# Hybrid attention block with compressed, selected and windowed branches and gated merge

A Trainium2 kernel in Tile, and a series of changes to it. Each change is traced through the code, then its result is given.

The kernel normalises and modulates `x`, projects it to queries, keys, values and gates, runs attention per unit and row block, and merges the branches into the output. Most projections split a float32 operand into a high and a low `F32R` part and accumulate three TensorE products in one PSUM bank; the eight banks are shared out as tags `s` (3), `pt` (2), `pv` (1) and `pj` (2). SBUF pools are stacked: `pro` and `vw` serve the prologue, then `kq`, `c1` and `at` take over their space. Data dependencies and slot releases order the engines, while `chain` and `after` add edges that fix issue order, such as the ScalarE chain `act` and the VectorE chain `dve`.

## The inputs

The reference program's inputs, by name, type and shape:

~~~text
x: float32 [1, 1024, 1024]
c: float32 [1, 1024]
w_ada: float32 [1, 1024, 3072]
b_ada: float32 [1, 3072]
g_pre: float32 [1, 1024]
g_post: float32 [1, 1024]
w_in: float32 [1, 1024, 5144]
pe_cmp_k: float32 [1, 32, 64]
pe_cmp_v: float32 [1, 32, 64]
w_cmp_k1: float32 [1, 2048, 256]
w_cmp_k2: float32 [1, 256, 64]
w_cmp_v1: float32 [1, 2048, 256]
w_cmp_v2: float32 [1, 256, 64]
w_o_nsa: float32 [1, 512, 1024]
w_o_swa: float32 [1, 512, 1024]
w_out: float32 [1, 1024, 1024]
sinks: float32 [1, 8]
~~~

## The kernel

This version passes the check below. Parts that the changes do not touch are left out, as marked.

~~~python
from contextlib import ExitStack
import concourse.bass as bass
import concourse.tile as tile
from concourse import mybir
from concourse.masks import make_identity
F32 = mybir.dt.float32
F32R = mybir.dt.float32r
AF = mybir.ActivationFunctionType
ALU = mybir.AluOpType
PSUM = bass.MemoryType.PSUM
DRAM = bass.MemoryType.DRAM
P = 128
D = 1024
S = 1024
HS = 512
KC = D // P
NT = S // P
EPS = 1e-6
LATE = (0.1, 0.1, 0.2, 0.6)
WARM = 30
WARM_2 = 8
KEEP = 2
WBUFS = 6
AHEAD = 3
PRIO = 1500
BIGF = 3.0e38
ADA_N = [8, 0, 9, 1, 10, 12, 14]
OFF_QA, OFF_KC, OFF_VC, OFF_KS, OFF_VS, OFF_KW, OFF_VW = 0, 512, 640, 768, 896, 1024, 1152
OFF_GN, OFF_ZA, OFF_QB, OFF_KB, OFF_VB, OFF_ZB, OFF_MG = 1280, 1304, 1816, 2328, 2456, 2584, 3096
def w_blocks():
    names, cols = [], []
    def add(name, pieces):
        names.append(name)
        cols.append(pieces)
# ... lines 35 to 52 left out
W_NAMES, W_COLS = w_blocks()
MERGE = [f"MB{m}" for m in range(8)] + [f"MA{m}" for m in range(8)]
SPILL = MERGE[KEEP:]
W_IDX = {n: i for i, n in enumerate(W_NAMES)}
def hybrid_kernel(tc, io, out):
    nc = tc.nc
    es = ExitStack()
    main = es.enter_context(tc.tile_pool(name="main", bufs=1))
    wp = es.enter_context(tc.tile_pool(name="wp", bufs=2))
    sm = es.enter_context(tc.tile_pool(name="sm", bufs=1, side="right"))
    dram = es.enter_context(tc.tile_pool(name="dram", bufs=1, space=DRAM))
    ps = es.enter_context(tc.tile_pool(name="ps", bufs=1, space=PSUM))
    BANKS = {"s": 3, "pt": 2, "pv": 1, "pj": 2}
    def bank(tag):
        return ps.tile([P, 512], F32, tag=tag, name=f"b_{tag}", bufs=BANKS[tag])
    last = {}
    def chain(tag, ins):
        if tag in last and last[tag].ins.engine == ins.ins.engine:
            tc.add_manual_dep(
                ins.ins, last[tag].ins.name,
                mybir.DependencyInfo(mybir.DependencyClass.NoSync, mybir.DependencyReason.DATA), reason=tag)
        last[tag] = ins
# ... lines 75 to 77 left out
    def mark(ins, columns):
        marks.append((done[0], ins))
        done[0] += columns / 2400
    def held(at):
        return next((ins for d, ins in reversed(marks) if d <= at), marks[0][1])
    def after(ins, other):
        tc.add_manual_dep(
            ins.ins, other.ins.name,
            mybir.DependencyInfo(mybir.DependencyClass.NoSync, mybir.DependencyReason.DATA), reason="pace")
    cyc = [0]
    def anybank():
        order = ["s", "pt", "pj", "s", "pv", "pt", "s", "pj"]
        cyc[0] += 1
        return bank(order[cyc[0] % 8])
    main.tile([P, 96], F32, name="pad")
    ident = main.tile([P, P], F32, name="ident")
    make_identity(nc, ident)
    ones = main.tile([P, P], F32, name="ones")
    nc.vector.memset(ones, 1.0)
    neg1 = sm.tile([P, 1], F32, name="neg1")
    nc.vector.memset(neg1, -0.5)
    smalls = sm.tile([P, 72], F32, name="smalls")
# ... lines 100 to 102 left out
    nsink = sm.tile([P, 8], F32, name="nsink")
    nc.vector.tensor_scalar(nsink, smalls[:, 40:48], -1.0, None, ALU.mult)
    cvalid = smalls[:, 48:49]
    c_col = smalls[:, 50:66].rearrange("p (k two) -> p k two", two=2)
    mod = sm.tile([P, 24], F32, name="mod")
    amod = sm.tile([P, 8], F32, name="amod")
    gates = sm.tile([P, NT, 3, 2, 4], F32, name="gates")
    hh = [[main.tile([P, HS], F32R, name=f"hh{k}", tag=f"hh{k}_{n}") for n in range(2)] for k in range(KC)]
    hl = [[main.tile([P, HS], F32R, name=f"hl{k}", tag=f"hl{k}_{n}") for n in range(2)] for k in range(KC)]
    o_dram = [dram.tile([P, S], F32, name=f"od{k}", tag=f"od{k}") for k in range(8)]
    KH = KC // 2
    def raw_half(src, shape=(P, KH, P)):
        raw = wp.tile(shape, F32, name="wraw", tag="wraw", bufs=3)
        chain("wraw", nc.sync.dma_start(raw, src))
        return raw, shape
    def split_half(raw, shape, low=None):
        wh = wp.tile(shape, F32R, name="wh", tag="wh", bufs=WBUFS)
        wl = wp.tile(shape, F32R, name="wl", tag="wl", bufs=WBUFS)
        if low is None and hold[0] is None:
            ins = nc.vector.tensor_copy(wh, raw)
            after(ins, last["dve"])
        else:
            ins = nc.scalar.copy(wh, raw)
        chain("wh", ins)
        if low is None:
            chain("wl", nc.gpsimd.tensor_tensor(wl, raw, wh.bitcast(F32), ALU.subtract))
        else:
            act(ins)
            low.append(lambda: chain("wl", dve(nc.vector.tensor_tensor(wl, raw, wh.bitcast(F32), ALU.subtract))))
        return wh, wl
    def load_half(src, shape=(P, KH, P), low=None):
        return split_half(*raw_half(src, shape), low=low)
    def load_block_raw(name):
        src = io["w_blk"][W_IDX[name]]
        return [raw_half(src[:, KH * j : KH * j + KH, :]) for j in range(2)]
    def load_block(name, low=None):
        return [split_half(*raw, low=low) for raw in load_block_raw(name)]
    def proj_half(w, half, get):
        t = get()
        for kc in range(KC):
            wh, wl = (x[:, kc % KH, :] for x in w[kc // KH])
            ins = nc.tensor.matmul(t, lhsT=wh, rhs=hh[kc][half], start=(kc == 0), stop=False)
            if kc == 0:
                chain("pj", ins)
                if hold[0] is not None:
                    after(ins, hold[0])
            nc.tensor.matmul(t, lhsT=wh, rhs=hl[kc][half], start=False, stop=False)
            nc.tensor.matmul(t, lhsT=wl, rhs=hh[kc][half], start=False, stop=(kc == KC - 1))
        return t
    attn_es = ExitStack()
    vp = attn_es.enter_context(tc.tile_pool(name="vp", bufs=1))
    V = [vp.tile([P, 6, 2, 64], F32R, name=f"V{i}", tag=f"V{i}") for i in range(NT)]
    kc2 = vp.tile([P, 2, 2, 64], F32R, name="kc2")
    vc2 = vp.tile([P, 2, 2, 64], F32R, name="vc2")
    def v_products(half, k, i, t, w):
        sl = slice(i * P, i * P + P)
        wh, wl = w
        return [
            lambda: nc.tensor.matmul(t[:, :408], lhsT=hh[k][half][:, sl], rhs=wh, start=(k == 0), stop=False),
            lambda: nc.tensor.matmul(t[:, :408], lhsT=hh[k][half][:, sl], rhs=wl, start=False, stop=False),
            lambda: nc.tensor.matmul(t[:, :408], lhsT=hl[k][half][:, sl], rhs=wh, start=False, stop=(k == KC - 1))]
    def f_products(k, j, t, w):
        wh, wl = (x[:, j * P : j * P + P] for x in w)
        return [
            lambda: nc.tensor.matmul(t, lhsT=wh, rhs=hh[k][0], start=(k == 0), stop=False),
            lambda: nc.tensor.matmul(t, lhsT=wl, rhs=hh[k][0], start=False, stop=False),
            lambda: nc.tensor.matmul(t, lhsT=wh, rhs=hl[k][0], start=False, stop=(k == KC - 1))]
    def in_turn(products, between=()):
        for n in range(3):
            if n == 2:
                for f in between:
                    f()
            for fs in products:
                ins = fs[n]()
                if n == 0:
                    chain("kout", ins)
    def dve(ins):
        chain("dve", ins)
        return ins
    def act(ins):
        chain("act", ins)
        return ins
    def v_out(i, t):
        tv = t[:, :384].rearrange("p (h d) -> p h d", h=6)
        high = nc.scalar.copy(V[i][:, :, 0, :], tv)
        low = nc.vector.tensor_tensor(V[i][:, :, 1, :], tv, V[i][:, :, 0, :].bitcast(F32), ALU.subtract)
        if i < 4:
            act(high)
            dve(low)
        else:
            waiting.append((high, low))
        ge = sm.tile([P, 24], F32, name="ge", tag="ge", bufs=2)
        nc.scalar.activation(ge, t[:, 384:408], AF.Exp, scale=-1.0)
        nc.vector.tensor_scalar(ge, ge, 2.0, 2.0, ALU.mult, ALU.add)
        nc.vector.reciprocal(gates[:, i].rearrange("p b g r -> p (b g r)"), ge)
    vw_all = {}
    waiting = []
    vw_es = ExitStack()
    vw_pool = vw_es.enter_context(tc.tile_pool(name="vw", bufs=1, side="right", reuse_waits="tile"))
    with tc.tile_pool(name="pro", bufs=1, reuse_waits="tile") as pro:
        def load(tile, src):
            chain("ld", nc.sync.dma_start(tile, src))
            return tile
        def new_wa():
            return pro.tile([P, D], F32, name="wa", tag="wa", bufs=8)
        def ada(blk, wa):
            dve(nc.vector.tensor_tensor_reduce(
                out=wa, in0=wa, in1=cb, scale=1.0, scalar=smalls[:, 8 + blk : 9 + blk],
                op0=ALU.mult, op1=ALU.add, accum_out=mod[:, blk : blk + 1]))
        def ada_products(blk, wn, t):
            for k in range(KC):
                chain("kout", nc.tensor.matmul(
                    t[:, 2 * blk : 2 * blk + 2], lhsT=wn[:, k * P : k * P + P], rhs=c_col[:, k, :],
                    start=(k == 0), stop=(k == KC - 1)))
        def ada_out(blk, t):
            dve(nc.vector.tensor_tensor(
                mod[:, blk : blk + 1], t[:, 2 * blk : 2 * blk + 1], smalls[:, 8 + blk : 9 + blk], ALU.add))
        def first_high(k, raw):
            wv = vw_pool.tile([P, 408], F32R, name="wvh", tag=f"wvh{k}")
            wf = wp.tile([P, 384], F32R, name="wh", tag="wh", bufs=WBUFS)
            act(nc.scalar.copy(wv, raw[:, :408]))
            chain("wh", act(nc.scalar.copy(wf, raw[:, 408:])))
            return wv, wf
        def first_low(k, raw, high):
            wv = vw_pool.tile([P, 408], F32R, name="wvl", tag=f"wvl{k}")
            wf = wp.tile([P, 384], F32R, name="wl", tag="wl", bufs=WBUFS)
            dve(nc.vector.tensor_tensor(wv, raw[:, :408], high[0].bitcast(F32), ALU.subtract))
            ins = dve(nc.vector.tensor_tensor(wf, raw[:, 408:], high[1].bitcast(F32), ALU.subtract))
            chain("wl", ins)
            return wv, wf
        def keep_warm(n):
            for _ in range(n):
                chain("kout", nc.tensor.matmul(spare[:, 128:256], lhsT=ones, rhs=ones, start=True, stop=True))
        def unit(xh, k, rstd):
            dve(nc.vector.scalar_tensor_tensor(xh, xh, g_pre[:, k : k + 1], rstd, ALU.mult, ALU.mult))
        def adapt_high(half, k, xh):
            sc, sh = mod[:, 8 + k : 9 + k], mod[:, k : k + 1]
            act(nc.scalar.activation(hh[k][half], xh, AF.Identity, bias=sh, scale=sc))
            act(nc.scalar.activation(xh, xh, AF.Identity, bias=sh, scale=sc))
        def adapt_low(half, k, xh):
            dve(nc.vector.tensor_tensor(hl[k][half], xh, hh[k][half].bitcast(F32), ALU.subtract))
        eps = sm.tile([P, 1], F32, name="eps")
        nc.vector.memset(eps, EPS)
        def spread_rows(sums, products):
            ms = sm.tile([P, 4], F32, name="ms", tag="ms", bufs=2)
            act(nc.scalar.activation(ms, sums, AF.Sqrt, scale=1.0 / D, bias=eps))
            dve(nc.vector.reciprocal(ms, ms))
            dg = pro.tile([P, 4, P], F32, name="dgr", tag="dgr", bufs=1)
            dve(nc.vector.tensor_tensor(
                dg, ident.unsqueeze(1).broadcast_to([P, 4, P]), ms.unsqueeze(2).broadcast_to([P, 4, P]), ALU.mult))
            t = bank("pv")
            products(lambda: chain("kout", nc.tensor.matmul(
                t, lhsT=ones, rhs=dg.rearrange("p i t -> p (i t)"), start=True, stop=True)))
            return t
        was = [new_wa() for _ in range(8)]
        raws = [pro.tile([P, 408 + 384], F32, name="wfr", tag="wfr", bufs=2) for _ in range(2)]
        vb = [bank(b) for b in ("s", "s", "s", "pt")]
        fb = [bank(b) for b in ("pj", "pj", "pt")]
        spare = fb[2]
        with tc.high_priority():
            keep_warm(WARM)
            total = bank("pv")
            xs = []
            for k in range(KC):
                xh = pro.tile([P, HS], F32, name="xh", tag="xh", bufs=10)
                xs.append(load(xh, io["xT"][k * P : k * P + P, :HS]))
                sq = pro.tile([P, HS], F32, name="sq", tag="sq", bufs=2)
                act(nc.scalar.activation(sq, xh, AF.Square))
                for i in range(4):
                    chain("kout", nc.tensor.matmul(
                        total[:, 2 * i : 2 * i + 2], lhsT=sq[:, i * P : i * P + P], rhs=ones[:, 0:2],
                        start=(k == 0 and i == 0), stop=(k == KC - 1 and i == 3)))
                keep_warm(4)
            nc.vector.tensor_scalar(b_sc, b_sc, 1.0, None, ALU.add)
            rstd = spread_rows(total[:, :8].rearrange("p (i two) -> p i two", two=2)[:, :, 0],
                               lambda f: (keep_warm(6), f()))
        n_wa = [0]
        def load_ada(blk):
            wa = was[n_wa[0]] if n_wa[0] < 8 else new_wa()
            n_wa[0] += 1
            if blk in ADA_N:
                return load(wa.rearrange("p (k t) -> p k t", k=KC), io["w_adaN"][ADA_N.index(blk)]), wa
            return load(wa, io["w_adaT"][blk * P : blk * P + P, :]), wa
        def load_first(k):
            raw = raws[k] if k < 2 else pro.tile([P, 408 + 384], F32, name="wfr", tag="wfr", bufs=2)
            return load(raw, io["w_first"][k])
        def loads(k):
            res = load_ada(8 + k)[1], load_ada(k)[1]
            return *res, load_first(k)
        ss1 = sm.tile([P, 4], F32, name="ss1")
        raw = load_first(0)
        ld = load_ada(8)[1], load_ada(0)[1], raw
        cb = load(pro.tile([P, D], F32, name="cb"), io["c"].partition_broadcast(P))
        ada_t = spare
        for j, blk in enumerate((8, 0)):
            ada_products(blk, ld[j], ada_t)
        keep_warm(WARM_2)
        t = pro.tile([P, HS], F32, name="rstd", tag="rstd", bufs=1)
        wh = first_high(0, ld[2])
        act(nc.scalar.copy(t, rstd))
        unit(xs[0], 0, rstd)
        rstd = t
        for blk in (8, 0):
            ada_out(blk, ada_t)
        ada_t = bank("pv")
        xs1 = []
        for k in range(KC):
            nxt = loads(k + 1) if k + 1 < KC else None
            adapt_high(0, k, xs[k])
            wl = first_low(k, ld[2], wh)
            vw = vw_all[k] = wh[0], wl[0]
            fw = wh[1], wl[1]
            if nxt:
                wh = first_high(k + 1, nxt[2])
                unit(xs[k + 1], k + 1, rstd)
            adapt_low(0, k, xs[k])
            between = []
            blks = [(b, wa) for b, wa in zip((8 + k + 1, k + 1), nxt)] if nxt else []
            for blk, wa in blks:
                if blk in ADA_N:
                    between.append(lambda blk=blk, wa=wa, t=ada_t: ada_products(blk, wa, t))
            prods = [v_products(0, k, i, vb[i], vw) for i in range(4)] + [f_products(k, j, fb[j], fw) for j in range(3)]
            in_turn(prods, between)
            for blk, wa in sorted(blks, key=lambda b: b[0] not in ADA_N):
                if blk in ADA_N:
                    ada_out(blk, ada_t)
                else:
                    ada(blk, wa)
            if k == KC - 2:
                t = spread_rows(ss1, lambda f: f())
                lows = []
                last["wraw"] = last["ld"]
                wk = load_block("KCR", lows)
                last["ld"] = last["wraw"]
            ld = nxt
            if k in (3, 4):
                for i in ((0, 1), (2, 3))[k - 3]:
                    xn = load(new_wa(), io["x"][HS + i * P : HS + i * P + P, :])
                    n_wa[0] += 1
                    act(nc.scalar.activation(xn, xn, AF.Square, accum_out=ss1[:, i : i + 1]))
        rstd = pro.tile([P, HS], F32, name="rstd", tag="rstd", bufs=1)
        act(nc.scalar.copy(rstd, t))
        for k in range(KC):
            xh = pro.tile([P, HS], F32, name="xh", tag="xh", bufs=10)
            xs1.append(load(xh, io["xT"][k * P : k * P + P, HS:]))
            if k == 3:
                last["wraw"] = last["ld"]
                raws = load_block_raw("VCR")
                last["ld"] = last["wraw"]
        last["wraw"] = last["ld"]
        for f in lows:
            f()
        unit(xs1[0], 0, rstd)
        unit(xs1[1], 1, rstd)
        v_out(3, vb[3])
        adapt_high(1, 0, xs1[0])
        lows = []
        wv = [split_half(*raw, low=lows) for raw in raws]
        for f in lows:
            f()
        adapt_low(1, 0, xs1[0])
        tk = proj_half(wk, 0, lambda: bank("pv"))
        tv = proj_half(wv, 0, lambda: bank("pt"))
        for k in range(1, KC):
            adapt_high(1, k, xs1[k])
            if k < 4:
                v_out(k - 1, vb[k - 1])
            if k + 1 < KC:
                unit(xs1[k + 1], k + 1, rstd)
            adapt_low(1, k, xs1[k])
        nc.vector.tensor_scalar(
            gates[:, 0, 0].rearrange("p g r -> p (g r)"), gates[:, 0, 0].rearrange("p g r -> p (g r)"),
            cvalid, None, ALU.mult)
    kq = attn_es.enter_context(tc.tile_pool(name="kq", bufs=1, reuse_waits="tile"))
    Q = {}
    K = {}
    def q_block(mixer, g, p, half, w, t=None, act=lambda i: i, dve=lambda i: i):
        if t is None:
            t = proj_half(w, half, lambda: bank("pj"))
        for r in range(2):
            h = 4 * g + 2 * p + r
            qs = -(2.0 ** (h + 1)) / 8.0
            q = kq.tile([P, HS], F32R, name="q", tag="q", bufs=8)
            src = t[64 * r : 64 * r + 64, :]
            hi, lo = q[64 * r : 64 * r + 64, :], q[64 - 64 * r : 128 - 64 * r, :]
            chain("q", act(nc.scalar.mul(hi, src, qs)))
            dve(nc.vector.scalar_tensor_tensor(lo, src, qs, hi.bitcast(F32), ALU.mult, ALU.subtract))
            Q[(mixer, h, half)] = q
    def k_block(keys, half, w, t=None, act=lambda i: i, dve=lambda i: i):
        if t is None:
            t = proj_half(w, half, lambda: bank("pj"))
        for r in range(2):
            src = t[64 * r : 64 * r + 64, :]
            pre, tag, bufs = (P, "kts", 6) if keys[r][0] == "slc" else (0, "kt", 8)
            khp = kq.tile([P, pre + HS], F32R, name="kh", tag=tag, bufs=bufs)
            klp = kq.tile([P, pre + HS], F32R, name="kl", tag=tag, bufs=bufs)
            kh, kl = khp[:, pre:], klp[:, pre:]
            hi, lo = kh[64 * r : 64 * r + 64, :], kl[64 * r : 64 * r + 64, :]
            chain(tag, act(nc.scalar.copy(hi, src)))
            if pre:
                nc.vector.tensor_copy(khp[:, pre - 64 : pre], kc2[:, 0, keys[r][1], :].bitcast(F32))
                nc.vector.tensor_copy(klp[:, pre - 64 : pre], kc2[:, 1, keys[r][1], :].bitcast(F32))
            dve(nc.vector.tensor_tensor(lo, src, hi.bitcast(F32), ALU.subtract))
            o0, o1 = 64 - 64 * r, 128 - 64 * r
            dve(nc.vector.tensor_copy(kh[o0:o1, :], hi.bitcast(F32)))
            dve(nc.vector.tensor_copy(kl[o0:o1, :], lo.bitcast(F32)))
            K[(keys[r], half)] = (khp, klp)
    def q_fills(mixer, g, half):
        return [lambda p=p: q_block(mixer, g, p, half, load_block(f"Q{mixer}{g}{p}")) for p in range(2)]
    def k_fills(mixer, g, half):
        if mixer == "B":
            return [lambda: k_block([("swa", 0), ("swa", 1)], half, load_block("KB"))]
        return [lambda: k_block([("slc", g), ("win", g)], half, load_block(f"KA{g}"))]
    def z_block(name, half, w):
        t = proj_half(w, half, lambda: bank("pj"))
        if half == 0:
            spilled[name] = dram.tile([P, S], F32, name=f"sp_{name}", tag=f"sp_{name}")
        sp = kq.tile([P, HS], F32, name="sp", tag="sp", bufs=1)
        nc.scalar.activation(sp, t, AF.Tanh, scale=0.5)
        nc.vector.scalar_tensor_tensor(sp, sp, 1.0, t, ALU.add, ALU.mult)
        nc.sync.dma_start(spilled[name][:, half * HS : half * HS + HS], sp)
    def z_fills(mixer, g):
        res = []
        for p in range(2):
            def block(name=f"Z{mixer}{2 * g + p}"):
                w = load_block(name)
                for half in range(2):
                    z_block(name, half, w)
            res.append(block)
        return res
    def z_halves(names):
        for name in names:
            w = load_block(name)
            for half in range(2):
                z_block(name, half, w)
                yield
    spilled = {}
    k_block([("swa", 0), ("swa", 1)], 0, None, fb[0], act, dve)
    q_block("B", 0, 0, 0, None, fb[1], act, dve)
    q_block("B", 0, 1, 0, None, fb[2], act, dve)
    vb = [bank("s") for _ in range(3)]
    for k in range(KC):
        in_turn([v_products(1, k, i, vb[i], vw_all[k]) for i in range(3)])
    for i in range(3):
        v_out(4 + i, vb[i])
    t = bank("s")
    for k in range(KC):
        in_turn([v_products(1, k, 3, t, vw_all[k])])
    v_out(7, t)
    for high, low in waiting:
        after(high, last["act"])
        after(low, last["dve"])
    vw_es.close()
    with tc.tile_pool(name="c1", bufs=1, reuse_waits="tile") as c1:
        flats = []
        raws = [c1.tile([P, S], F32, name="craw", tag="craw", bufs=2) for _ in range(2)]
        for raw, t in zip(raws, (tk, tv)):
            nc.scalar.copy(raw[:, :HS], t)
        for raw, w in zip(raws, (wk, wv)):
            nc.scalar.copy(raw[:, HS:], proj_half(w, 1, lambda: bank("pj")))
        def blocks_of(side):
            raw = raws[side]
            pe = sm.tile([P, 2, 16], F32, name="pe", tag="pe", bufs=2)
            nc.scalar.dma_start(pe, io["peT"][side])
            flat = c1.tile([P, 16, P], F32, name="flat", tag="flat", bufs=1)
            nc.gpsimd.memset(flat[:, :, 126:], 0.0)
            for g in range(2):
                rg = raw[64 * g : 64 * g + 64, :].rearrange("p (b l) -> p l b", l=16)
                for j in range(2):
                    nc.vector.tensor_tensor(
                        flat[64 * j : 64 * j + 64, :, 63 * g : 63 * g + 63], rg[:, :, j : j + 63],
                        pe[64 * g : 64 * g + 64, j].unsqueeze(2).broadcast_to([64, 16, 63]), ALU.add)
            flats.append(flat)
        def mlp(side):
            flat = flats[side]
            fh = c1.tile([P, 16, P], F32R, name="fh", tag="fh", bufs=1)
            fl = c1.tile([P, 16, P], F32R, name="fl", tag="fl", bufs=1)
            nc.vector.tensor_copy(fh, flat)
            nc.vector.tensor_tensor(fl, flat, fh.bitcast(F32), ALU.subtract)
            t = bank("pt")
            for n in range(8):
                raw = c1.tile([P, HS], F32, name="w1raw", tag="w1raw", bufs=5)
                chain("w1raw", nc.sync.dma_start(raw, io["w1"][side, n]))
                w1h, w1l = (kq.tile([P, P + HS], F32R, name="w1", tag="kts", bufs=6)[:, :HS] for _ in range(2))
                chain("kts", nc.vector.tensor_copy(w1h, raw))
                nc.vector.tensor_tensor(w1l, raw, w1h.bitcast(F32), ALU.subtract)
                for l in (2 * n, 2 * n + 1):
                    h, lo = (x[:, l % 2 * 256 : l % 2 * 256 + 256] for x in (w1h, w1l))
                    nc.tensor.matmul(t[:, :256], lhsT=fh[:, l, :], rhs=h, start=(l == 0), stop=False)
                    nc.tensor.matmul(t[:, :256], lhsT=fh[:, l, :], rhs=lo, start=False, stop=False)
                    nc.tensor.matmul(t[:, :256], lhsT=fl[:, l, :], rhs=h, start=False, stop=(l == 15))
            he = c1.tile([P, 256], F32, name="he", tag="he", bufs=1)
            nc.scalar.activation(he[:126], t[:126, :256], AF.Exp, scale=-1.0)
            nc.vector.tensor_scalar(he[:126], he[:126], 1.0, None, ALU.add)
            nc.vector.reciprocal(he[:126], he[:126])
            nc.vector.tensor_tensor(he[:126], t[:126, :256], he[:126], ALU.mult)
            t = bank("pt")
            for k in range(2):
                nc.tensor.transpose(t[:, k * P : k * P + 126], he[:126, k * P : k * P + P], ident[:126, :126])
            h1T = c1.tile([P, 2, 126], F32, name="h1T", tag="h1T", bufs=1)
            nc.vector.tensor_copy(h1T, t[:, :256].rearrange("p (k r) -> p k r", k=2)[:, :, :126])
            t = bank("pt")
            if side == 0:
                w2 = c1.tile([P, 2, P], F32, name="w2k", tag="w2")
# ... lines 507 to 509 left out
                kcf = c1.tile([P, 2, 64], F32, name="kcf", tag="cf")
                nc.vector.memset(kcf, 0.0)
                nc.vector.tensor_copy(kcf[:, :, :63], t[:, :126].rearrange("p (g c) -> p g c", g=2))
                nc.vector.tensor_copy(kc2[:, 0], kcf)
                nc.vector.tensor_tensor(kc2[:, 1], kcf, kc2[:, 0].bitcast(F32), ALU.subtract)
            else:
                w2 = c1.tile([P, 2, 64], F32, name="w2v", tag="w2")
# ... lines 517 to 522 left out
                vcf = c1.tile([P, 2, 64], F32, name="vcf", tag="cf")
                nc.vector.memset(vcf, 0.0)
                nc.vector.tensor_copy(vcf[:63], t[:63, :128].rearrange("p (g c) -> p g c", g=2))
                nc.vector.tensor_copy(vc2[:, :, 0, :], vcf)
                nc.vector.tensor_tensor(vc2[:, :, 1, :], vcf, vc2[:, :, 0, :].bitcast(F32), ALU.subtract)
        zs = z_halves([f"Z{m}{b}" for m, b in (("B", 0), ("B", 1), ("B", 2), ("B", 3), ("A", 0), ("A", 1))])
        with tc.high_priority(offset=500):
# ... lines 530 to 535 left out
    at = attn_es.enter_context(tc.tile_pool(name="at", bufs=1, reuse_waits="tile"))
    DC = at.tile([P, S], F32, name="DC")
    nc.scalar.dma_start(DC, io["DC"])
    tables = {}
    def load_tables(mixer):
        tab = at.tile([P, HS + P], F32, name="tab", tag="tab", bufs=1)
        if mixer == "B":
            nc.scalar.dma_start(tab[:, :256], io["DB"])
            tables["DB"] = tab[:, :256]
        else:
            nc.scalar.dma_start(tab[:, : HS + 120], io["DA"])
            tables["DW"], tables["DCMP"] = tab[:, :HS], tab[:, HS : HS + 120]
    def chunks(lo, hi):
        res = []
        for half in range(2):
            a, b = max(lo, 4 * half), min(hi, 4 * half + 3)
            if a <= b:
                res.append((half, a, b - a + 1))
        return res
    cmp_scores = {}
    pcs = []
    for n in range(8):
        pcs.append(at.tile([P, P], F32, name=f"pc{n}", tag=f"pc{n}"))
        nc.vector.memset(pcs[n], 0.0)
    pc_next = [0]
    def pc_row():
        pc_next[0] += 1
        return pcs[pc_next[0] % 8]
    def scores(mixer, g, i, br):
        half, qo = i // 4, (i % 4) * P
        if br == "cmp":
            parts = [(0, 0, 0)]
        else:
            first = {"slc": 0, "win": max(0, i - 4), "swa": max(0, i - 1)}[br]
            parts = chunks(first, i)
        n = len(parts)
        if br != "cmp" or i % 4 == 3:
            mins = sm.tile([P, 2, 4], F32, name="mins", tag="mins", bufs=4)
        sums = sm.tile([P, 4], F32, name="sums", tag="sums", bufs=4)
        rr = sm.tile([P, 4], F32, name="rr", tag="rr", bufs=4)
# ... lines 576 to 582 left out
        else:
            if with_cmp:
                cmp_scores[(g, i)] = (sm.tile([P, 1, 4], F32, name="minc", tag="minc", bufs=2), [])
            rows = []
        for r in range(4):
            h = 4 * g + r
            if len(rows) < 4:
                q = Q[(mixer, h, half)][:, qo : qo + P]
                row = pc_row() if br == "cmp" else at.tile([P, width], F32, name=tag, tag=tag, bufs=bufs)
# ... lines 592 to 655 left out
    def weigh(mixer, g, i, br, tiles, pv, first, last):
# ... lines 657 to 662 left out
        for n, (off, kw, v) in enumerate(todo):
# ... lines 664 to 670 left out
            ph = at.tile([P, 512], F32R, name="ph", tag="ph", bufs=2)
            pl = at.tile([P, 512], F32R, name="pl", tag="pl", bufs=2)
# ... lines 673 to 678 left out
    def finish(mixer, g, i, pv):
        zt = at.tile([64, 4, P], F32, name="zt", tag="zt", bufs=1)
# ... lines 681 to 684 left out
        ot = at.tile([64, 512], F32, name="ot", tag="ot", bufs=1)
# ... lines 686 to 694 left out
    def add_spill(name):
        def block(half, w):
            if half == 0:
                w.extend(load_block(name))
                spilled[name] = dram.tile([P, S], F32, name=f"sp_{name}", tag=f"sp_{name}")
            t = proj_half(w, half, lambda: bank("pj"))
            sp = kq.tile([P, HS], F32, name="sp", tag="sp", bufs=1)
            nc.scalar.copy(sp, t)
            nc.sync.dma_start(spilled[name][:, half * HS : half * HS + HS], sp)
        w = []
        for half in range(2):
            late.append(lambda half=half: block(half, w))
# ... lines 707 to 719 left out
    for u, (mixer, g) in enumerate(units):
# ... lines 721 to 726 left out
        at_step = {}
        def spread(fs, lo, hi):
            for n, f in enumerate(fs):
                at_step.setdefault(int(lo + (hi - lo) * n / len(fs)), []).append(f)
# ... lines 731 to 740 left out
        def second(task):
            i, br, tiles = task
            if br == brs[0]:
                pvs[i] = bank("pv")
            weigh(mixer, g, i, br, tiles, pvs[i], br == brs[0], br == brs[-1])
            if br == brs[-1]:
                finish(mixer, g, i, pvs.pop(i))
# ... lines 748 to 770 left out
    with tc.tile_pool(name="ot", bufs=1, reuse_waits="tile") as op:
        oh = [op.tile([P, S], F32R, name=f"oh{k}", tag=f"oh{k}") for k in range(8)]
        ol = [op.tile([P, S], F32R, name=f"ol{k}", tag=f"ol{k}") for k in range(8)]
        ym = {}
        def tmp(tag, bufs=2):
            return op.tile([P, HS], F32, name=tag, tag=tag, bufs=bufs)
# ... lines 777 to 783 left out
        def merge_gate(name, half, dst):
            if name in spilled:
                nc.sync.dma_start(dst, spilled[name][:, half * HS : half * HS + HS])
                nc.scalar.activation(dst, dst, AF.Sigmoid)
            else:
                nc.scalar.activation(dst, proj_half(blocks[name], half, anybank), AF.Sigmoid)
        blocks = {}
        early = {}
        for n, name in enumerate(MERGE[:KEEP]):
            sg = op.tile([P, S], F32, name="sgm", tag=f"ym{7 - n}")
# ... lines 794 to 796 left out
            early[name] = sg
        def gated(m, c, side, emit):
            wo = load_half(io["w_o"][side, m])
            name = f"M{c}{m}"
# ... lines 801 to 814 left out
        for m in range(8):
            ym[m] = op.tile([P, S], F32, name=f"ym{m}", tag=f"ym{m}")
# ... lines 817 to 819 left out
        def w_out_block(k):
            a, b = [], []
            for n in range(2):
                ns = slice(n * HS, n * HS + HS)
                raw = wp.tile([P, HS], F32, name="wraw", tag="wraw", bufs=3)
                nc.sync.dma_start(raw, io["w_out"][k * P : (k + 1) * P, ns])
                a.append(main.tile([P, HS], F32R, name=f"woh{k}", tag=f"hh{k}_{n}"))
                b.append(main.tile([P, HS], F32R, name=f"wol{k}", tag=f"hl{k}_{n}"))
                nc.vector.tensor_copy(a[n], raw)
                nc.gpsimd.tensor_tensor(b[n], raw, a[n].bitcast(F32), ALU.subtract)
            woh.append(a)
            wol.append(b)
        for m in range(8):
            def emit(sl, ty, sg):
                nc.vector.tensor_tensor(sg, ty, sg, ALU.mult)
                nc.gpsimd.tensor_tensor(ym[m][:, sl], ym[m][:, sl], sg, ALU.add)
            gated(m, "A", 0, emit)
            places = [(f"oh{m + 4}", f"ol{m + 4}")] * 4 + [("ym0", "ym1"), ("ym2", "ym3"), ("ym4", "ym5"), ("oh0", "ol0")]
            ymh.append(op.tile([P, S], F32R, name=f"ymh{m}", tag=places[m][0]))
            yml.append(op.tile([P, S], F32R, name=f"yml{m}", tag=places[m][1]))
# ... lines 840 to 857 left out
        ggb = op.tile([P, D], F32, name="ggb")
# ... lines 859 to 866 left out
        for i in range(NT):
# ... lines 868 to 870 left out
            ss = sm.tile([P, 2], F32, name="ss", tag="ss", bufs=2)
# ... lines 872 to 886 left out
            rs = sm.tile([P, 1], F32, name="rs", tag="rs", bufs=2)
# ... lines 888 to 895 left out
def kernel(**inputs):
# ... lines 897 to 910 left out
    def percol(v):
        return v.reshape(-1, P).T
# ... lines 913 to 921 left out
    def dist(d, bad):
        return np.where(bad, np.float32(1e30), d.astype(np.float32)).astype(np.float32)
    j = np.arange(S)[None, :]
    d = p + 896 - j
    DC = dist(d, d < 0)
    j = np.arange(HS)[None, :]
    d = 512 + p - j
    DW = dist(d, (d < 0) | (d >= 512))
    j = np.arange(256)[None, :]
    d = 128 + p - j
    DB = dist(d, (d < 0) | (d >= 128))
    d = p - 16 * (np.arange(120)[None, :] - 56) - 31
    DCMP = dist(d, d < 0)
    def lay_w1(w):
        return w.reshape(2, 8, 2, 64, 256).transpose(1, 0, 3, 2, 4).reshape(8, P, HS)
    def lay_pe(w):
        return np.tile(w.reshape(2, 16, 64).transpose(2, 0, 1), (2, 1, 1))
    def lay_wo(w):
        return w.reshape(4, P, 8, P).transpose(2, 1, 0, 3)
# ... lines 941 to 960 left out
    io = {k[3:]: nc.dram_tensor(k, v.shape, mybir.dt.from_np(v.dtype), kind="ExternalInput").ap()
          for k, v in arrays.items()}
    out = nc.dram_tensor("out_0", (S, D), F32, kind="ExternalOutput").ap()
# ... lines 964 to 968 left out
~~~

## The check

Each version is built for the chip and then run in the instruction-level simulator with its race detector on. The run must end, and the outputs must be finite and agree with the reference within bounds. A version can fail by a data race (a PSUM bank conflict among them), a semaphore race, a deadlock, NaN or inf, wrong values, a read of memory that it has not written, or a refusal by the build. The simulator fills memory that was never written with NaN and refuses most reads of bytes that still belong to an earlier tile. Tile gives a tile its slot at its first write; tiles of one tag take their slots in the order in which the code first writes them, while other ready work may be reordered; a deadlock over slots is found when the kernel is built.

## Change 1, to the kernel above

~~~diff
--- before.py
+++ after.py
@@ -218,13 +218,13 @@
             dve(nc.vector.tensor_tensor(
                 mod[:, blk : blk + 1], t[:, 2 * blk : 2 * blk + 1], smalls[:, 8 + blk : 9 + blk], ALU.add))
         def first_high(k, raw):
-            wv = vw_pool.tile([P, 408], F32R, name="wvh", tag=f"wvh{k}")
+            wv = pro.tile([P, 408], F32R, name="wvh", tag=f"wvh{k}")
             wf = wp.tile([P, 384], F32R, name="wh", tag="wh", bufs=WBUFS)
             act(nc.scalar.copy(wv, raw[:, :408]))
             chain("wh", act(nc.scalar.copy(wf, raw[:, 408:])))
             return wv, wf
         def first_low(k, raw, high):
-            wv = vw_pool.tile([P, 408], F32R, name="wvl", tag=f"wvl{k}")
+            wv = pro.tile([P, 408], F32R, name="wvl", tag=f"wvl{k}")
             wf = wp.tile([P, 384], F32R, name="wl", tag="wl", bufs=WBUFS)
             dve(nc.vector.tensor_tensor(wv, raw[:, :408], high[0].bitcast(F32), ALU.subtract))
             ins = dve(nc.vector.tensor_tensor(wf, raw[:, 408:], high[1].bitcast(F32), ALU.subtract))
~~~

The change allocates the `wvh` and `wvl` tiles in `pro` instead of `vw_pool`, leaving their readers and the rest of `vw_pool`'s handling where they were. Two things are to be checked: whether `pro` has room for the sixteen added tiles beside its own, and whether every tile in `vw_all` still owns its bytes when `v_products(1, ...)` reads it after the `with` block of `pro`.

`wvh` and `wvl` are sixteen tiles of 408 × 4 = 1,632 bytes per partition, 26,112 in all. `vw_pool` was entered before `pro` and closed after it, so these bytes already stood beside `pro` for its whole life. Moving them leaves the total unchanged, and there is room.

`kq` is laid over the space `pro` leaves, and `k_block` and `q_block` write its first tiles. Such a write waits until the tiles left there are released, and a release waits for every accessor, the later `v_products(1, ...)` included. The bytes stay owned, but a `kq` tile that takes them has to wait for those reads, and nothing printed keeps the first `kq` tiles off them.

`v_products(1, k, 3, t, ...)` needs a fourth `s` bank. All three hold `vb`, freed by `v_out(4)` to `v_out(6)`, whose `high` copies are ordered by `after(high, last["act"])` behind the last `hi` of `q_block`, a `kq` write. That write waits for `wvh`, `wvh` for the bank, the bank for `high`, and `high` for that write. `k_block` and `q_block` cannot finish reading `fb[0]` and `fb[1]`, which keep both `pj` banks, so the next `proj_half` stops too.

Verdict: it deadlocks.

Result: the version deadlocked.

~~~text
DeadlockException: Deadlock detected!
Tile wraw_1406 (needed by I-1407, InstDMACopy from kernel.py::116) is waiting for a slot of tag 'wraw' (without tag= or offset=, a tile's tag is its name) of pool 'wp' (bufs=3); all of that tag's slots are held by wraw_1333, wraw_1335, wraw_1404.
Tile b_pj_1021 (needed by I-1022, InstMatmult from kernel.py::144) is waiting for a slot of tag 'pj' of pool 'ps' (bufs=2); all of that tag's slots are held by b_pj_161, b_pj_162.
Tile b_s_982 (needed by I-983, InstMatmult from kernel.py::161) is waiting for a slot of tag 's' of pool 'ps' (bufs=3); all of that tag's slots are held by b_s_889, b_s_890, b_s_891.
If the tiles on a line above must be live at the same time, raise bufs= for their tag or give some of them another tag.
[cut]
~~~

## Change 2, to the kernel above

~~~diff
--- before.py
+++ after.py
@@ -197,8 +197,6 @@
         nc.vector.reciprocal(gates[:, i].rearrange("p b g r -> p (b g r)"), ge)
     vw_all = {}
     waiting = []
-    vw_es = ExitStack()
-    vw_pool = vw_es.enter_context(tc.tile_pool(name="vw", bufs=1, side="right", reuse_waits="tile"))
     with tc.tile_pool(name="pro", bufs=1, reuse_waits="tile") as pro:
         def load(tile, src):
             chain("ld", nc.sync.dma_start(tile, src))
@@ -218,13 +216,13 @@
             dve(nc.vector.tensor_tensor(
                 mod[:, blk : blk + 1], t[:, 2 * blk : 2 * blk + 1], smalls[:, 8 + blk : 9 + blk], ALU.add))
         def first_high(k, raw):
-            wv = vw_pool.tile([P, 408], F32R, name="wvh", tag=f"wvh{k}")
+            wv = pro.tile([P, 408], F32R, name="wvh", tag=f"wvh{k}")
             wf = wp.tile([P, 384], F32R, name="wh", tag="wh", bufs=WBUFS)
             act(nc.scalar.copy(wv, raw[:, :408]))
             chain("wh", act(nc.scalar.copy(wf, raw[:, 408:])))
             return wv, wf
         def first_low(k, raw, high):
-            wv = vw_pool.tile([P, 408], F32R, name="wvl", tag=f"wvl{k}")
+            wv = pro.tile([P, 408], F32R, name="wvl", tag=f"wvl{k}")
             wf = wp.tile([P, 384], F32R, name="wl", tag="wl", bufs=WBUFS)
             dve(nc.vector.tensor_tensor(wv, raw[:, :408], high[0].bitcast(F32), ALU.subtract))
             ins = dve(nc.vector.tensor_tensor(wf, raw[:, 408:], high[1].bitcast(F32), ALU.subtract))
@@ -373,6 +371,15 @@
         nc.vector.tensor_scalar(
             gates[:, 0, 0].rearrange("p g r -> p (g r)"), gates[:, 0, 0].rearrange("p g r -> p (g r)"),
             cvalid, None, ALU.mult)
+        vb = [bank("s") for _ in range(3)]
+        for k in range(KC):
+            in_turn([v_products(1, k, i, vb[i], vw_all[k]) for i in range(3)])
+        for i in range(3):
+            v_out(4 + i, vb[i])
+        t = bank("s")
+        for k in range(KC):
+            in_turn([v_products(1, k, 3, t, vw_all[k])])
+        v_out(7, t)
     kq = attn_es.enter_context(tc.tile_pool(name="kq", bufs=1, reuse_waits="tile"))
     Q = {}
     K = {}
@@ -440,19 +447,6 @@
     k_block([("swa", 0), ("swa", 1)], 0, None, fb[0], act, dve)
     q_block("B", 0, 0, 0, None, fb[1], act, dve)
     q_block("B", 0, 1, 0, None, fb[2], act, dve)
-    vb = [bank("s") for _ in range(3)]
-    for k in range(KC):
-        in_turn([v_products(1, k, i, vb[i], vw_all[k]) for i in range(3)])
-    for i in range(3):
-        v_out(4 + i, vb[i])
-    t = bank("s")
-    for k in range(KC):
-        in_turn([v_products(1, k, 3, t, vw_all[k])])
-    v_out(7, t)
-    for high, low in waiting:
-        after(high, last["act"])
-        after(low, last["dve"])
-    vw_es.close()
     with tc.tile_pool(name="c1", bufs=1, reuse_waits="tile") as c1:
         flats = []
         raws = [c1.tile([P, S], F32, name="craw", tag="craw", bufs=2) for _ in range(2)]
~~~

The change drops `vw_pool`, allocates `wvh` and `wvl` in `pro`, moves the second-half `v_products` and `v_out` calls to the end of the `pro` block, and removes the loop over `waiting`. Two things are to be checked: whether the `s` banks can be handed over while `fb` is still unread, and whether `kq` tiles write former `pro` bytes only after the last read of `vw_all`.

The first-half `vb[0]` to `vb[2]` hold the three `s` banks and are read by `v_out(0)` to `v_out(2)` in the loop over `range(1, KC)`. `fb` holds both `pj` banks and one `pt` bank, `tk` holds `pv`, and `tv` holds the `pt` bank that `v_out(3, vb[3])` freed. The new `vb` therefore takes `s` banks that owe nothing to `fb`. The fourth bank needs only `v_out(4)` to `v_out(6)`, which write `V[i]`, `ge` and `gates`. `waiting` is still filled, but no loop turns it into edges, so no `high` or `low` is ordered behind a `kq` write.

Each `wvh` is read by two matmuls per row block, four row blocks and two halves, 16 in all; each `wvl` by 8. All of them are now traced inside `pro`. A `kq` tile over those bytes waits for the release, which follows the last of these reads. The reads need `hh[k][1]`, `hl[k][1]` and `s` banks, and none of these needs `kq`. The wait runs one way, and the 26,112 bytes only change sides.

Verdict: it passes the check.

Result: the version passed the check.

## Change 3, on top of change 2

~~~diff
--- before.py
+++ after.py
@@ -189,14 +189,11 @@
         if i < 4:
             act(high)
             dve(low)
-        else:
-            waiting.append((high, low))
         ge = sm.tile([P, 24], F32, name="ge", tag="ge", bufs=2)
         nc.scalar.activation(ge, t[:, 384:408], AF.Exp, scale=-1.0)
         nc.vector.tensor_scalar(ge, ge, 2.0, 2.0, ALU.mult, ALU.add)
         nc.vector.reciprocal(gates[:, i].rearrange("p b g r -> p (b g r)"), ge)
     vw_all = {}
-    waiting = []
     with tc.tile_pool(name="pro", bufs=1, reuse_waits="tile") as pro:
         def load(tile, src):
             chain("ld", nc.sync.dma_start(tile, src))
@@ -319,19 +316,20 @@
             for blk, wa in blks:
                 if blk in ADA_N:
                     between.append(lambda blk=blk, wa=wa, t=ada_t: ada_products(blk, wa, t))
-            prods = [v_products(0, k, i, vb[i], vw) for i in range(4)] + [f_products(k, j, fb[j], fw) for j in range(3)]
-            in_turn(prods, between)
+            if k == KC - 2:
+                t = spread_rows(ss1, between.append)
+            in_turn([v_products(0, k, i, vb[i], vw) for i in range(4)] + [f_products(k, j, fb[j], fw) for j in range(3)],
+                    between)
+            if k == KC - 2:
+                lows = []
+                last["wraw"] = last["ld"]
+                wk = load_block("KCR", lows)
+                last["ld"] = last["wraw"]
             for blk, wa in sorted(blks, key=lambda b: b[0] not in ADA_N):
                 if blk in ADA_N:
                     ada_out(blk, ada_t)
                 else:
                     ada(blk, wa)
-            if k == KC - 2:
-                t = spread_rows(ss1, lambda f: f())
-                lows = []
-                last["wraw"] = last["ld"]
-                wk = load_block("KCR", lows)
-                last["ld"] = last["wraw"]
             ld = nxt
             if k in (3, 4):
                 for i in ((0, 1), (2, 3))[k - 3]:
@@ -383,7 +381,7 @@
     kq = attn_es.enter_context(tc.tile_pool(name="kq", bufs=1, reuse_waits="tile"))
     Q = {}
     K = {}
-    def q_block(mixer, g, p, half, w, t=None, act=lambda i: i, dve=lambda i: i):
+    def q_block(mixer, g, p, half, w, t=None):
         if t is None:
             t = proj_half(w, half, lambda: bank("pj"))
         for r in range(2):
@@ -392,10 +390,10 @@
             q = kq.tile([P, HS], F32R, name="q", tag="q", bufs=8)
             src = t[64 * r : 64 * r + 64, :]
             hi, lo = q[64 * r : 64 * r + 64, :], q[64 - 64 * r : 128 - 64 * r, :]
-            chain("q", act(nc.scalar.mul(hi, src, qs)))
-            dve(nc.vector.scalar_tensor_tensor(lo, src, qs, hi.bitcast(F32), ALU.mult, ALU.subtract))
+            chain("q", nc.scalar.mul(hi, src, qs))
+            nc.vector.scalar_tensor_tensor(lo, src, qs, hi.bitcast(F32), ALU.mult, ALU.subtract)
             Q[(mixer, h, half)] = q
-    def k_block(keys, half, w, t=None, act=lambda i: i, dve=lambda i: i):
+    def k_block(keys, half, w, t=None):
         if t is None:
             t = proj_half(w, half, lambda: bank("pj"))
         for r in range(2):
@@ -409,10 +407,10 @@
             if pre:
                 nc.vector.tensor_copy(khp[:, pre - 64 : pre], kc2[:, 0, keys[r][1], :].bitcast(F32))
                 nc.vector.tensor_copy(klp[:, pre - 64 : pre], kc2[:, 1, keys[r][1], :].bitcast(F32))
-            dve(nc.vector.tensor_tensor(lo, src, hi.bitcast(F32), ALU.subtract))
+            nc.vector.tensor_tensor(lo, src, hi.bitcast(F32), ALU.subtract)
             o0, o1 = 64 - 64 * r, 128 - 64 * r
-            dve(nc.vector.tensor_copy(kh[o0:o1, :], hi.bitcast(F32)))
-            dve(nc.vector.tensor_copy(kl[o0:o1, :], lo.bitcast(F32)))
+            nc.vector.tensor_copy(kh[o0:o1, :], hi.bitcast(F32))
+            nc.vector.tensor_copy(kl[o0:o1, :], lo.bitcast(F32))
             K[(keys[r], half)] = (khp, klp)
     def q_fills(mixer, g, half):
         return [lambda p=p: q_block(mixer, g, p, half, load_block(f"Q{mixer}{g}{p}")) for p in range(2)]
@@ -444,9 +442,9 @@
                 z_block(name, half, w)
                 yield
     spilled = {}
-    k_block([("swa", 0), ("swa", 1)], 0, None, fb[0], act, dve)
-    q_block("B", 0, 0, 0, None, fb[1], act, dve)
-    q_block("B", 0, 1, 0, None, fb[2], act, dve)
+    k_block([("swa", 0), ("swa", 1)], 0, None, fb[0])
+    q_block("B", 0, 0, 0, None, fb[1])
+    q_block("B", 0, 1, 0, None, fb[2])
     with tc.tile_pool(name="c1", bufs=1, reuse_waits="tile") as c1:
         flats = []
         raws = [c1.tile([P, S], F32, name="craw", tag="craw", bufs=2) for _ in range(2)]
~~~

The change removes `waiting`, defers the `spread_rows` matmul into `between`, loads `KCR` before the `ada` steps, and removes the `act` and `dve` parameters of `q_block` and `k_block`. Two things are to be checked: whether `ada_t` is fully read before `spread_rows` writes the single `pv` bank, and whether the `act` left in `k_block` resolves to a function whose ordering edges close no cycle.

Into the `pv` bank `ada_t` go blocks 9 and 1 at `k` = 0, then 10, 12 and 14 at `k` = 1, 3 and 5. At `k` = `KC - 2` = 6 the blocks are 15 and 7, neither in `ADA_N`, so `between` holds only the matmul of `spread_rows`. `ada_out(14, ada_t)` is traced at `k` = 5, and the new `pv` tile gets its slot at that matmul, after `ada_t` is released. `in_turn` runs `between` at `n == 2`, so `t` is written before the `rstd` copy reads it. The `ada` steps issue no DMA and write no `wh` tile, so loading `KCR` earlier keeps those orders; both still precede `adapt_high(0, 7, ...)`.

In `k_block` the name `act` now resolves to `def act(ins)` of `hybrid_kernel`, which calls `chain("act", ins)` and returns `ins`. Each edge leads to an instruction traced earlier, first the last one of `adapt_high(1, 7, ...)`, then, in the printed lines, older `k_block` copies; those of one tag were already tied by `chain(tag, ...)`. `waiting` is gone, so `v_out(4)` to `v_out(7)` wait on no `kq` write, and `kq` can wait for `wvh` without a circle.

Verdict: it passes the check.

Result: the version passed the check.
